# A change to a kernel

A Trainium2 kernel in raw Bass. Each change is traced through the code before it is run; then its result is given, and at the end why.

## The inputs

From the reference program:

~~~python
D_MODEL = 1024
BATCH = 1
SEQ = 128
DEPTH = 1
DEC_BATCH = 1
DEC_SEQ = 1024
PAST_LEN = 128
GRID_W = 64
MIX_W = D_MODEL
GLA_WIDTH = 512
GLA_HEADS = 4
GLA_DK = 64
GLA_DV = 128
GLA_LORA = 16
GLA_GATE_NORM = 16.0
GLA_CHUNK = 64
SWA_WIDTH = 512
SWA_HEAD_DIM = 64
SWA_HEADS = 8
SWA_KV_HEADS = 2
SWA_GROUP = 4
WINDOW = 128
ATTN_BLOCK = 128
ROPE_BASE = 10000.0
N_EXPERTS = 64
TOP_K = 8
N_EXPERT_GROUPS = 8
TOPK_GROUPS = 4
EXPERT_FF = 128
SHARED_FF = 256
ROUTED_SCALE = 2.5
EPS = 1e-6
IN_SIZES = (256, 256, 512, 512, 32, 512, 128, 128)
IN_COLS = 2336
kernel_name = "hybrid_gla_swa_moe_diffusion_step"
_drawn_inputs = setup_inputs
def setup_inputs(seed: int = 0) -> dict:
    key = jax.random.key(seed)
    ks = jax.random.split(key, 32)
    L, D = DEPTH, D_MODEL
    def nrm(k, shape, scale):
        return jax.random.normal(k, shape, jnp.float32) * scale
    return {
        "x_prompt": nrm(ks[0], (BATCH, SEQ, D), 1.0),
        "x_sample": nrm(ks[1], (DEC_BATCH, DEC_SEQ, D), 1.0),
        "c": nrm(ks[2], (DEC_BATCH, D), 1.0),
        "cache_swa_k": nrm(ks[3], (DEC_BATCH, L, PAST_LEN, SWA_KV_HEADS, SWA_HEAD_DIM), 1.0),
        "cache_swa_v": nrm(ks[4], (DEC_BATCH, L, PAST_LEN, SWA_KV_HEADS, SWA_HEAD_DIM), 1.0),
        "state_gla_fwd": nrm(ks[5], (DEC_BATCH, L, GLA_HEADS, GLA_DK, GLA_DV), 0.5),
        "state_gla_bwd": nrm(ks[6], (DEC_BATCH, L, GLA_HEADS, GLA_DK, GLA_DV), 0.5),
        "c_ctx": nrm(ks[7], (D,), 1.0),
        "w_ada": nrm(ks[8], (L, D, 6 * D), 0.5 * D ** -0.5),
        "b_ada": nrm(ks[9], (L, 6 * D), 0.02),
        "norm_attn_g": 1.0 + nrm(ks[10], (L, D), 0.05),
        "norm_ffn_g": 1.0 + nrm(ks[11], (L, D), 0.05),
        "w_in": nrm(ks[12], (L, D, IN_COLS), D ** -0.5),
        "gla_wa_f": nrm(ks[13], (L, GLA_LORA, GLA_HEADS * GLA_DK), GLA_LORA ** -0.5),
        "gla_ba_f": nrm(ks[14], (L, GLA_HEADS * GLA_DK), 0.1),
        "gla_wa_b": nrm(ks[15], (L, GLA_LORA, GLA_HEADS * GLA_DK), GLA_LORA ** -0.5),
        "gla_ba_b": nrm(ks[16], (L, GLA_HEADS * GLA_DK), 0.1),
        "gla_norm_g": 1.0 + nrm(ks[17], (L, GLA_DV), 0.05),
        "swa_sink": nrm(ks[18], (L, SWA_HEADS), 0.5),
        "w_out": nrm(ks[19], (L, MIX_W, D), MIX_W ** -0.5),
        "router_w": nrm(ks[20], (L, D, N_EXPERTS), D ** -0.5),
        "router_bias": nrm(ks[21], (L, N_EXPERTS), 0.01),
        "exp_w_gate": nrm(ks[22], (L, N_EXPERTS, D, EXPERT_FF), D ** -0.5),
        "exp_w_up": nrm(ks[23], (L, N_EXPERTS, D, EXPERT_FF), D ** -0.5),
        "exp_w_down": nrm(ks[24], (L, N_EXPERTS, EXPERT_FF, D), EXPERT_FF ** -0.5),
        "sh_w_gate": nrm(ks[25], (L, D, SHARED_FF), D ** -0.5),
        "sh_w_up": nrm(ks[26], (L, D, SHARED_FF), D ** -0.5),
        "sh_w_down": nrm(ks[27], (L, SHARED_FF, D), SHARED_FF ** -0.5),
        "final_norm_g": 1.0 + nrm(ks[28], (D,), 0.05),
    }
def setup_inputs(seed=0):
    import zlib
    import numpy as np
    out = dict(_drawn_inputs(seed))
    spreads = {}
    factors = {'state_gla_fwd': 8.0, 'state_gla_bwd': 8.0, 'gla_norm_g': 2.678, 'swa_sink': 8.0}
    for name, (base, spread) in spreads.items():
        noise = np.random.default_rng([zlib.crc32(name.encode()), seed]).standard_normal(out[name].shape)
        drawn = base * np.exp(spread * noise) if base else spread * noise
        out[name] = jnp.asarray(drawn.astype(out[name].dtype))
    for name, factor in factors.items():
        out[name] = (out[name] * factor).astype(out[name].dtype)
    return out
~~~

## The kernel

This version passes the check below. Parts that the changes do not touch are left out, as marked.

~~~python
from contextlib import ExitStack
import concourse.bass as bass
from concourse import mybir
F32 = mybir.dt.float32
BF16 = mybir.dt.bfloat16
I32 = mybir.dt.int32
ALU = mybir.AluOpType
ACT = mybir.ActivationFunctionType
AX = mybir.AxisListType
P = 128
D = 1024
KD = D // P
NT = 9
T = NT * P
# ... lines 15 to 17 left out
FF = 128
FS = 256
NE = 64
TOPK = 8
# ... lines 22 to 27 left out
def project(nc, dram, keep):
    with ExitStack() as ctx:
        def sb(name, shape, dt=F32):
            return ctx.enter_context(nc.sbuf_tensor(name, shape, dt))
        def sem(name):
            return nc.alloc_semaphore(name)
# ... lines 34 to 50 left out
        ssq = sb("ssq", [P, NT])
        std = sb("std", [P, NT])
        rstd = sb("rstd", [P, NT])
        hT = keep["hT"]
# ... lines 55 to 91 left out
        def source(k):
            kind, _, t = outs[k]
# ... lines 94 to 158 left out
        def _(pe):
# ... lines 160 to 220 left out
            for kk in range(4, len(outs)):
                kind, m, t = outs[kk]
# ... lines 223 to 251 left out
        def _(act):
# ... lines 253 to 286 left out
            def evac(k):
                kind, m, t = outs[k]
# ... lines 289 to 316 left out
        def _(dve):
# ... lines 318 to 370 left out
            def evac(k):
                kind, m, t = outs[k]
# ... lines 373 to 404 left out
def linear_attention(nc, dram, keep):
    with ExitStack() as ctx:
        def sb(name, shape, dt=F32):
            return ctx.enter_context(nc.sbuf_tensor(name, shape, dt))
        def ps(name, shape):
            return ctx.enter_context(nc.psum_tensor(name, shape, F32))
        def sem(name):
            return nc.alloc_semaphore(name)
# ... lines 413 to 419 left out
        FILL = [("vg", half, t) for g in (1, 2) for half in range(2) for t in range(g * G, g * G + G)]
# ... lines 421 to 427 left out
        wab, mask, S0, hT = keep["wab"], keep["gla_mask"], keep["S0"], keep["hT"]
# ... lines 429 to 510 left out
        def _(pe):
            filled = [0]
            def fill(n):
                for k in range(filled[0], min(filled[0] + n, NF)):
                    kind, half, t = FILL[k]
# ... lines 516 to 636 left out
        def _(act):
            nc.scalar.preload_act_table_set("natural_log_exp_and_others")
            steps = [0]
            def step(ins):
                steps[0] += 1
                ins.then_inc(act_step, 1)
                act.wait_ge(act_step, steps[0])
# ... lines 644 to 654 left out
            def factors(u):
# ... lines 656 to 673 left out
                whole, part, sign = (FQI, FKS, -c) if m < 2 else (FKS, FQI, c)
# ... lines 675 to 685 left out
            def keep_fill(upto):
                for k in range(kept[0], min(upto, NF)):
                    kind, half, t = FILL[k]
                    act.wait_ge(fill_done, k + 1)
                    src, cols = fill_bank(k), slice(half * 256, half * 256 + 256)
# ... lines 691 to 752 left out
        def _(dve):
            steps = [0]
            def step(ins):
                steps[0] += 1
                ins.then_inc(dve_step, 1)
                dve.wait_ge(dve_step, steps[0])
# ... lines 759 to 804 left out
            def keep_scores(u):
# ... lines 806 to 809 left out
                sel = mask[:, m // 2, :].unsqueeze(1).to_broadcast([P, 2, P])
# ... lines 811 to 860 left out
def window_attention(nc, dram, keep):
    with ExitStack() as ctx:
        def sb(name, shape, dt=F32):
            return ctx.enter_context(nc.sbuf_tensor(name, shape, dt))
        def ps(name, shape):
            return ctx.enter_context(nc.psum_tensor(name, shape, F32))
        def sem(name):
            return nc.alloc_semaphore(name)
        NH, HD = 8, 64
        ITEMS, RING, FIRST = 8, 3, 16
# ... lines 871 to 925 left out
        def values(slot, g):
            cols = slice(P + g * HD, P + g * HD + HD)
# ... lines 928 to 1154 left out
        def _(dve):
# ... lines 1156 to 1160 left out
            def step(ins):
                steps[0] += 1
                ins.then_inc(step_done, 1)
                dve.wait_ge(step_done, steps[0])
# ... lines 1165 to 1187 left out
            def finish(t):
# ... lines 1189 to 1192 left out
                dve.tensor_tensor(keep["qs"][:, t, :].rearrange("p (h d) -> p h d", d=HD),
                                  ps_o[t % 2][:].rearrange("p (h d) -> p h d", d=HD),
                                  rden[:, t, :].unsqueeze(2).to_broadcast([P, NH, HD]), ALU.mult).then_inc(att_done, 1)
# ... lines 1196 to 1219 left out
HALF = P // 2
NBMAX = 104
TAB = NBMAX + 4
# ... lines 1223 to 1229 stand in the diff
            return ctx.enter_context(nc.sbuf_tensor(name, shape, dt))
        def ps(name, shape):
            return ctx.enter_context(nc.psum_tensor(name, shape, F32))
        def sem(name):
            return nc.alloc_semaphore(name)
        GE = 8
        wf = keep["w"][:].rearrange("p s n -> p (s n)")
        wof = wf[:, KD * T:KD * (T + D)]
# ... lines 1238 to 1243 left out
        h2 = [sb(f"h2_{i}", [P, D]) for i in range(2)]
        ssq = sb("ssq2", [P, NT])
        lnm = sb("lnm2", [P, NT])
        rstd = sb("rstd2", [P, NT])
        rb = sb("rb", [P, NE])
        before = sb("before", [P, GE * GE])
# ... lines 1250 to 1253 left out
        iota = sb("iota", [P, P])
        rcol = sb("route_cols", [P, NT + 4])
        tokp1, spare, shift, blk = rcol[:, 0:NT], rcol[:, NT:NT + 1], rcol[:, NT + 1:NT + 2], rcol[:, NT + 2:NT + 4]
        sc = sb("r_sc", [P, NE])
        sel = sb("r_sel", [P, NE])
# ... lines 1259 to 1261 left out
        cm2 = sb("r_cm2", [P, GE, GE])
        rank = sb("r_rank", [P, GE])
# ... lines 1264 to 1274 stand in the diff
        start = rof[:, 3 * NE:4 * NE]
        ebc = rof[:, 4 * NE:6 * NE].rearrange("p (c e) -> p c e", c=2)
        slot = rof[:, 1024:1024 + NT * NE].rearrange("p (t e) -> p t e", e=NE)
        s8, r8, b8 = (rof[:, 2048 + i * 128:2048 + i * 128 + NT * TOPK].rearrange("p (t k) -> p t k", k=TOPK) for i in range(3))
        s8i, r8i = (rof[:, 2560 + i * 128:2560 + i * 128 + NT * TOPK].bitcast(I32).rearrange("p (t k) -> p t k", k=TOPK) for i in range(2))
        ebf = sb("r_ebf", [P, 2])
# ... lines 1281 to 1289 stand in the diff
        t6 = [mixT[i].rearrange("p j n -> p (j n)") for i in range(2)]
        ps_t = ps("ps_t4", [P, 2, 512])
        ps_o = ps("ps_o4", [P, 2, 512])
        ps_h = ps("ps_h4", [P, 2, 512])
# ... lines 1294 to 1296 left out
        ps_tab = ps_r[:, 64:64 + 2 * TAB].rearrange("p (v b) -> p v b", v=2)
# ... lines 1298 to 1300 left out
        tab_written, first_w, first_x, gi_made = sem("tab_written"), sem("first_w_in"), sem("first_x_in"), sem("first_gi")
# ... lines 1302 to 1305 left out
        r_done, exp_done, h2_out = sem("r_done"), sem("exp4_done"), [sem(f"h2_out{i}") for i in range(2)]
        const_in, wgu_in, wd_in = sem("r_const_in"), sem("wgu_in"), sem("wd_in")
# ... lines 1308 to 1314 stand in the diff
        block = ctx.enter_context(nc.Block())
        @block.sync
        def _(sp):
            for j in range(KD):
                sp.dma_start(wo[:, j, :], dram["w_out"][j * P:(j + 1) * P, :]).then_inc(w_in[j], 16)
            def load_rows(w, s):
                dst = rows[:, w, :, :] if w < 3 else g2rows[:]
                sp.dma_start(dst.rearrange("p c n -> p (c n)"),
                             dram["mod_rows"][0:1, s * 2 * D:(s + 1) * 2 * D].to_broadcast([P, 2 * D])).then_inc(rows_in[w], 16)
            def load_x(t):
                sp.dma_start(keep["x1"][:, t, :], dram["x"](t)).then_inc(x_in[t], 16)
# ... lines 1326 to 1333 left out
            sp.dma_start(rb[:], dram["router_bias"].to_broadcast([P, NE])).then_inc(const_in, 16)
            sp.dma_start(before[:], dram["before"].to_broadcast([P, GE * GE])).then_inc(const_in, 16)
            sp.dma_start(upperf[:], dram["upper"]).then_inc(const_in, 16)
            sp.dma_start(iota[:], dram["iota"].to_broadcast([P, P])).then_inc(const_in, 16)
# ... lines 1338 to 1355 stand in the diff
            def turn_mix(t):
# ... lines 1357 to 1394 left out
            def gate_up(t):
                if t == 0:
                    pe.wait_ge(wgu_in, 32)
                    pe.wait_ge(mixT_act, NT)
                    pe.wait_ge(mixT_dve, NT)
                if t >= 2:
                    pe.wait_ge(h_done, t - 1)
                if t == NT - 1:
                    pe.wait_ge(h2T_act, NT)
                    pe.wait_ge(h2T_dve, NT)
                for j in range(KD):
                    last = pe.matmul(ps_t[:, t % 2, :].rearrange("p (k f) -> p k f", k=2), keep["h2T"][:, j, t * P:(t + 1) * P],
                                     wgu[:, :, j * FS:(j + 1) * FS], start=(j == 0), stop=(j == KD - 1))
                last.then_inc(gu_done, 1)
            def turn_hid(t):
                pe.wait_ge(h_done, t + 1)
                if t >= 1:
                    pe.wait_ge(hT_kept, t)
                for k in range(2):
                    last = pe.transpose(ps_s[:, k * P:(k + 1) * P], h_sh[t % 2][:, k * P:(k + 1) * P], keep["ident"][:])
                last.then_inc(hT_done, 1)
            def down(t):
                pe.wait_ge(hT_kept, t + 1)
# ... lines 1418 to 1420 left out
                elif t < NT - 1:
                    pe.wait_ge(t_done, t)
                else:
                    pe.wait_ge(eb_kept, 1)
                for q in range(2):
# ... lines 1426 to 1432 stand in the diff
                    out = ps_n[t // 8][:, (t % 8) * NE:(t % 8 + 1) * NE]
# ... lines 1434 to 1437 left out
                    last = pe.matmul(ps_n[1][:, NE:2 * NE], ones[:], Mb[:, s, :], start=(s == 0), stop=(s == NT - 1))
# ... lines 1439 to 1445 stand in the diff
                last.then_inc(tab_done, 1)
            turn_mix(0)
            for t in range(NT):
# ... lines 1449 to 1451 left out
                if t >= 2:
# ... lines 1453 to 1460 stand in the diff
            gate_up(2)
# ... lines 1462 to 1465 left out
            gate_up(3)
            for t in range(4, NT):
                turn_hid(t - 2)
                down(t - 3)
                gate_up(t)
                if t == 5:
                    pe.wait_ge(eb_done, 1)
                    for c in range(2):
                        last = pe.matmul(ps_e[:, c, :], ebf[:, c:c + 1], keep["ident"][:], start=True, stop=True)
                    last.then_inc(eb_turned, 1)
# ... lines 1476 to 1484 stand in the diff
        @block.scalar
        def _(act):
# ... lines 1487 to 1492 left out
            def square(t):
                act.wait_ge(x1_done, t + 1)
                act.activation(h2[t % 2][:], keep["x1"][:, t, :], ACT.Square, accum_out=ssq[:, t:t + 1]).then_inc(ssq_done, 1)
                act.wait_ge(ssq_done, t + 1)
                act.activation(lnm[:, t:t + 1], ssq[:, t:t + 1], ACT.Ln, scale=1.0 / D, bias=keep["eps"][:]).then_inc(ln_done, 1)
                act.wait_ge(ln_done, t + 1)
                act.activation(rstd[:, t:t + 1], lnm[:, t:t + 1], ACT.Exp, scale=-0.5).then_inc(rstd_done, 1)
# ... lines 1500 to 1503 left out
            def logit_exp(t):
                act.wait_ge(r_done, t + 1)
                act.activation(gate[:, t, :], ps_r[:, 0:NE], ACT.Exp, scale=-1.0).then_inc(exp_done, 1)
            def silu(t):
# ... lines 1508 to 1510 left out
                act.activation(s_sh[t % 2], ps_t[:, t % 2, 0:FS], ACT.Silu).then_inc(silu_done, 1)
            def keep_hid(t):
                act.wait_ge(hT_done, t + 1)
                if t >= 2:
                    act.wait_ge(down_done, t - 1)
                act.activation(hT_sh[t % 2], ps_s, ACT.Copy).then_inc(hT_kept, 1)
# ... lines 1517 to 1533 left out
            for t in range(3, NT):
                silu(t)
# ... lines 1536 to 1538 left out
        def _(pool):
            pool.wait_ge(rows_in[2], 16)
# ... lines 1541 to 1581 stand in the diff
            steps = [0]
            def step(ins):
                steps[0] += 1
                ins.then_inc(dve_step, 1)
                dve.wait_ge(dve_step, steps[0])
# ... lines 1587 to 1591 left out
            def residual(t):
# ... lines 1593 to 1596 left out
                if t >= 2:
                    dve.wait_ge(h2_out[t % 2], 16 * (t // 2))
                    dve.wait_ge(h2T_done, t - 1)
                dve.tensor_tensor(h2[t % 2][:], ps_o[:].rearrange("p n k -> p (n k)"), rows[:, 0, c, :], ALU.mult).then_inc(gx_done, 1)
                dve.wait_ge(gx_done, t + 1)
                dve.wait_ge(x_in[t], 16)
                dve.tensor_tensor(keep["x1"][:, t, :], keep["x1"][:, t, :], h2[t % 2][:], ALU.add).then_inc(x1_done, 1)
# ... lines 1604 to 1607 left out
                dve.scalar_tensor_tensor(out=h2[t % 2][:], in0=keep["x1"][:, t, :], scalar=rstd[:, t:t + 1],
                                         in1=rows[:, 1, cond_of(t), :], op0=ALU.mult, op1=ALU.mult).then_inc(sc_done, 1)
            def h_half(t):
                dve.wait_ge(h2T_done, t + 1)
                dve.tensor_copy(keep["h2T"][:, 4:8, t * P:(t + 1) * P],
                                ps_h[:, 1, :].rearrange("p (j t) -> p j t", j=4)).then_inc(h2T_dve, 1)
            def pick(t):
                dve.wait_ge(exp_done, t + 1)
                if t == 0:
                    dve.wait_ge(const_in, 80)
# ... lines 1618 to 1638 left out
                sel3 = sel[:].rearrange("p (g e) -> p g e", g=GE)
# ... lines 1640 to 1642 left out
                step(dve.max(best[:], sel[:]))
                step(dve.match_replace(m, best[:], sel[:], -3e38))
# ... lines 1645 to 1659 stand in the diff
                    dve.wait_ge(hT_done, t - 1)
                dve.tensor_tensor(h_sh[t % 2], s_sh[t % 2], ps_t[:, t % 2, FS:2 * FS], ALU.mult).then_inc(h_done, 1)
            def keep_shared(t):
                dve.wait_ge(down_done, t + 1)
                if t == 0:
                    dve.wait_ge(rows_in[3], 16)
                if t >= 2:
                    dve.wait_ge(x_done, t - 1)
                dve.tensor_tensor(t6[t % 2], down_bank(t)[:].rearrange("p n k -> p (n k)"), keep["g2"][:, cond_of(t), :], ALU.mult).then_inc(t_done, 1)
            def slots():
# ... lines 1670 to 1684 left out
                dve.tensor_scalar(b8, s8, -1.0, None, ALU.add)
                step(dve.tensor_scalar(s8i, s8, -1.0, None, ALU.add))
                step(dve.tensor_scalar(r8i, s8i, P - 1, None, ALU.bitwise_and))
                step(dve.tensor_copy(r8, r8i))
                step(dve.tensor_tensor(b8, b8, r8, ALU.subtract))
                step(dve.tensor_scalar(b8, b8, 1.0 / P, None, ALU.mult))
# ... lines 1691 to 1700 stand in the diff
                step(last)
                step(dve.tensor_reduce(ebf[:], ebc, AX.X, ALU.add))
                dve.tensor_scalar(ebf[:], ebf[:], float(NE - 1), None, ALU.min).then_inc(eb_done, 1)
                dve.tensor_scalar(pairs[:], inc[0:1, :], 1.0, None, ALU.add)
                step(dve.tensor_scalar(lasti[:], inc[0:1, NE - 1:NE], 7.0, None, ALU.add))
                dve.tensor_scalar(keep["bend"][:, 0:NE], pairs[:], 1, None, ALU.logical_shift_right)
# ... lines 1707 to 1710 left out
                dve.tensor_copy(keep["bend"][:, NE:NE + 2], lastf[:, 1:3])
# ... lines 1712 to 1714 left out
            def write_table():
# ... lines 1716 to 1726 stand in the diff
                    mix_half(t + 1)
# ... lines 1728 to 1740 left out
            keep_shared(0)
            places(0)
            hidden(3)
            keep_shared(1)
            places(1)
# ... lines 1746 to 1765 stand in the diff
            dram["exp_w_down"].rearrange("(e p) n -> e p n", p=P))
def experts(nc, dram, keep):
    with ExitStack() as ctx:
        def sb(name, shape, dt=F32):
            return ctx.enter_context(nc.sbuf_tensor(name, shape, dt))
        def ps(name, shape):
            return ctx.enter_context(nc.psum_tensor(name, shape, F32))
        def sem(name):
            return nc.alloc_semaphore(name)
        AHEAD = 4
        FOURS = NBMAX // 4
        w = keep["w"]
# ... lines 1778 to 1789 stand in the diff
        ps_g = [ps(f"ps_g5_{i}", [P, 512]) for i in range(2)]
        ps_h = ps("ps_h5", [P, 512])
        ps_y = ps("ps_y5", [P, D])
# ... lines 1793 to 1805 stand in the diff
        w_ready = sem("w_ready")
# ... lines 1807 to 1810 left out
        xT_done, xT_act, xT_dve = sem("xT5_done"), sem("xT5_act"), sem("xT5_dve")
# ... lines 1812 to 1817 stand in the diff
            sem("std7_done"), sem("rstd7_done"), sem("out7_done"))
        stored, all_down = sem("stored"), sem("all_down")
        def fours(eng, body):
            blocks = eng.value_load(keep["bend"][0:1, NE - 1:NE], min_val=NE // 2, max_val=NBMAX)
# ... lines 1822 to 1827 left out
        def first(i):
            return isinstance(i, int)
        def expert_of(eng, b, half):
            return eng.value_load(keep["bexp"][0:1, bass.ds(b * 2 + half, 1)], min_val=0, max_val=NE - 1)
        block = ctx.enter_context(nc.Block())
        @block.sync
        def _(sp):
# ... lines 1835 to 1843 left out
            def replace(o, i, wait=True):
                if wait:
                    last = sp.value_load(keep["bend"][0:1, bass.ds(o * NW + (i - 1), 1)], min_val=0, max_val=NBMAX)
                    sp.wait_ge(down_done, last)
# ... lines 1848 to 1871 left out
            sp.wait_ge(down_done, last + 1)
# ... lines 1873 to 1883 left out
            sp.dma_start(fg, dram["final_g"].to_broadcast([P, D])).then_inc(fg_in, 16)
# ... lines 1885 to 1890 left out
            for t in range(NT):
                sp.wait_ge(out_done, t + 1)
                sp.dma_start(dram["y_out"](t), keep["x1"][:, t, :]).then_inc(stored, 16)
            sp.wait_ge(stored, 16 * NT)
        @block.gpsimd
        def _(pool):
            def gather(k, b):
                pool.tensor_copy(gi[k][:], keep["tab"][:, b, 0:1]).then_inc(gi_done, 1)
                pool.wait_ge(gi_done, b + 1 - X_EARLY)
                pool.sem_inc(passed, 1)
# ... lines 1901 to 1911 stand in the diff
                        pool.wait_ge(y_out[k], i * 16)
                        pool.sem_inc(passed, 1)
                    if not (first(i) and k < 2):
                        pool.wait_ge(y_out[(k + 2) % 4], (i + k // 2) * 16)
                        pool.sem_inc(passed, 1)
                    pool.tensor_copy(si[k][:], keep["tab"][:, b, 1:2]).then_inc(si_done, 1)
# ... lines 1918 to 1925 left out
            for k in range(4):
                pool.wait_ge(x_in[k], before + (16 if k < X_EARLY else 32))
        @block.tensor
        def _(pe):
# ... lines 1930 to 1937 left out
            def down(par, b, slot):
                pe.wait_ge(hT_kept, b + 1)
                pe.wait_ge(own_d_done, b + 1)
                for n in range(2):
                    cols = slice(n * 512, (n + 1) * 512)
                    pe.matmul(ps_y[0:HALF, cols], hT[par][:, 0:HALF], w[:, slot * 3 + 2, cols], start=True, stop=True)
                    last = pe.matmul(ps_y[HALF:P, cols], hT[par][:, HALF:P], own_d[:, cols], start=True, stop=True)
# ... lines 1945 to 1951 stand in the diff
                for k in range(4):
                    b, par = i * 4 + k, k % 2
                    e = expert_of(pe, b, 0)
                    slot = e % NW
                    if not (first(i) and k == 0):
# ... lines 1957 to 1960 left out
                    pe.wait_ge(xT_dve, b + 1)
# ... lines 1962 to 1985 left out
            def add_early(t):
# ... lines 1987 to 1996 stand in the diff
                    pe.wait_ge(sum_in[t % NB][i], 16 * (t // NB + 1))
                    up = pe.matmul(ps_high[t % 3], keep["ident"][:], sums[:, t % NB, i, H:D], start=(i == 1), stop=(i == 3))
                    if i == 3:
                        up.then_inc(high_done, 1)
                    low = pe.matmul(ps_low[t % 3], keep["ident"][:], sums[:, t % NB, i, 0:H], start=False, stop=(i == 3))
                low.then_inc(low_done, 1)
        def move_x(eng, copy, done, half, par, b, wait):
            eng.wait_ge(xT_done, b + 1)
            if wait:
                eng.wait_ge(gu_done, b - 1)
            copy(xT[par][:, half * 512:(half + 1) * 512], ps_x[:, half * 512:(half + 1) * 512]).then_inc(done, 1)
        def move_y(eng, copy, done, half, k, b, n):
            eng.wait_ge(down_done, b + 1)
            if n is not None:
                eng.wait_ge(y_out[k], n)
            copy(y[k][:, half * 512:(half + 1) * 512], ps_y[:, half * 512:(half + 1) * 512]).then_inc(done, 1)
# ... lines 2013 to 2017 left out
        def _(act):
            nc.scalar.preload_act_table_set("silu_and_others")
            def copy(out, in_):
                return act.activation(out, in_, ACT.Copy)
            move_x(act, copy, xT_act, 0, 0, 0, False)
            def own_down(b, wait):
                e = expert_of(act, b, 1)
                act.wait_ge(w_ready, e + 1)
                if wait:
                    act.wait_ge(down_done, b)
                copy(own_d[:], w[:, (e % NW) * 3 + 2, :]).then_inc(own_d_done, 1)
            def body(i):
                for k in range(4):
                    b, par = i * 4 + k, k % 2
# ... lines 2032 to 2045 stand in the diff
            nc.scalar.preload_act_table_set("sqrt_and_others")
            for t in range(NT):
                act.wait_ge(x_done, t + 1)
                if t >= 1:
                    act.wait_ge(ssq_done, t)
                act.activation(junk, keep["x1"][:, t, :], ACT.Square, accum_out=ssq[:, t:t + 1]).then_inc(ssq_done, 1)
                act.wait_ge(ssq_done, t + 1)
# ... lines 2053 to 2076 stand in the diff
            move_y(dve, dve.tensor_copy, y_dve, 1, 3, last, before)
            def pair(t):
# ... lines 2079 to 2082 left out
            def total(t):
                s = sums[:, t % NB, :, H:D]
                g2 = keep["g2"][:, cond_of(t), :]
# ... lines 2086 to 2091 left out
                dve.tensor_tensor(r[t % 2][:, H:D], r[t % 2][:, H:D], g2[:, H:D], ALU.mult).then_inc(g_done, 1)
                dve.wait_ge(g_done, 2 * t + 2)
                dve.tensor_tensor(keep["x1"][:, t, :], keep["x1"][:, t, :], r[t % 2], ALU.add).then_inc(x_done, 1)
            def norm(t):
# ... lines 2096 to 2098 left out
                dve.reciprocal(rstd[:, t:t + 1], std[:, t:t + 1]).then_inc(rstd_done, 1)
                dve.wait_ge(rstd_done, t + 1)
                dve.scalar_tensor_tensor(out=keep["x1"][:, t, :], in0=keep["x1"][:, t, :], scalar=rstd[:, t:t + 1], in1=fg,
                                         op0=ALU.mult, op1=ALU.mult).then_inc(out_done, 1)
# ... lines 2103 to 2111 left out
def program(nc, dram):
    with ExitStack() as ctx:
        def sb(name, shape, dt=F32):
            return ctx.enter_context(nc.sbuf_tensor(name, shape, dt))
        keep = {
            "ident": sb("ident", [P, P]),
            "eps": sb("eps", [P, 1]),
            "vcol": sb("vcol", [P, V_ROWS]),
            "mod": sb("mod", [P, 16, 2]),
            "condT": sb("condT", [P, KD, 2]),
            "fold": sb("fold", [P, 2]),
        }
# ... lines 2124 to 2130 stand in the diff
                build(nc, dram, keep)
        with ExitStack() as mixer:
            def sb(name, shape, dt=F32):
                return mixer.enter_context(nc.sbuf_tensor(name, shape, dt))
            keep["mix"] = sb("mix", [P, 2 * NT * 512])
            keep["gg"] = keep["mix"][:, 0:NT * 512].rearrange("p (t n) -> p t n", n=512)
            keep["qs"] = keep["mix"][:, NT * 512:].rearrange("p (t n) -> p t n", n=512)
            with ExitStack() as inner:
                def sb(name, shape, dt=F32):
                    return inner.enter_context(nc.sbuf_tensor(name, shape, dt))
# ... lines 2141 to 2150 left out
                with nc.sbuf_tensor("hT", [P, KD, T], F32) as hT, nc.sbuf_tensor("late", [P, 2 * KD * 256], F32) as late:
                    keep["hT"], keep["late"] = hT, late
                    keep["late_half"] = lambda half: late[:, half * KD * 256:(half + 1) * KD * 256].rearrange("p (j n) -> p j n", n=256)
                    stage(project)
                    stage(linear_attention)
                stage(window_attention)
# ... lines 2157 to 2165 stand in the diff
                with nc.sbuf_tensor("w_exp", [P, NW * 3, D], F32) as w:
                    keep["w"] = w
                    keep["h2T"] = w[:].rearrange("p s n -> p (s n)")[:, 0:KD * T].rearrange("p (j t) -> p j t", t=T)
                    stage(out_and_route)
                    stage(experts)
def rope_table():
# ... lines 2172 to 2175 left out
    table = np.zeros((8 * P, 2, 2, 2, quarter), np.float32)
# ... lines 2177 to 2182 left out
def route_columns():
    import numpy as np
    slot = np.arange(P)
    cols = [t * P + slot + 1 for t in range(NT)]
# ... lines 2187 to 2223 left out
    dram = {n: nc.dram_tensor("in_" + n, x.shape, mybir.dt.from_np(x.dtype), kind="ExternalInput").ap() for n, x in host.items()}
    dram["x"] = lambda t: dram["xp"] if t == 0 else dram["xs"][(t - 1) * P:t * P, :]
    for n, s in outs:
        dram[n] = nc.dram_tensor("out_" + n, s, F32, kind="ExternalOutput").ap()
# ... lines 2228 to 2232 left out
~~~

## The check

Each version is built for the chip and then run in the instruction-level simulator with its race detector on. The run must end, and the outputs must be finite and agree with the reference within bounds. A version can fail by a data race, a semaphore race, a deadlock, NaN or inf, wrong values, a read of memory that it has not written, or a refusal by the build. The simulator fills memory that was never written with NaN and refuses most reads of bytes that still belong to an earlier tile.

## Change 1, to the kernel above

~~~diff
--- before.py
+++ after.py
@@ -1223,7 +1223,12 @@
 SUM_ROWS = T + P
 NOWHERE = 1 << 20
 NW = 8
-W_EARLY = X_EARLY = 3
+W_EARLY = 3
+X_EARLY = 2
+XW = D + NE
+X_AT = 6 * D
+SMALL_AT = X_AT + 2 * XW
+BEND_AT = SMALL_AT + 6 * FF
 def out_and_route(nc, dram, keep):
     with ExitStack() as ctx:
         def sb(name, shape, dt=F32):
@@ -1264,11 +1269,9 @@
         gm = sb("r_gm", [P, GE])
         best = sb("r_best", [P, TOPK])
         wsum = sb("r_wsum", [P, 1])
-        eq = sb("r_eq", [P, TOPK, NE])
         M = sb("r_M", [P, NT, NE])
         Mb = sb("r_Mb", [P, NT, NE], BF16)
         gate = sb("r_gate", [P, NT, NE])
-        g8 = sb("r_g8", [P, NT, TOPK])
         nbi = rof[:, 0:NE].bitcast(I32)
         nb = rof[:, NE:2 * NE]
         inc = rof[:, 2 * NE:3 * NE]
@@ -1281,9 +1284,10 @@
         lasti = sb("r_lasti", [1, 1], I32)
         pairs = sb("r_pairs", [1, NE], I32)
         lastf = sb("r_lastf", [1, 3])
-        place = [wof[:, i * 1024:(i + 1) * 1024].rearrange("p (k r) -> p k r", r=P) for i in range(2)]
-        entry = [wof[:, 2048 + i * 2048:2048 + i * 2048 + 2 * TOPK * TAB].rearrange("p (k v b) -> p k v b", v=2, b=TAB) for i in range(2)]
+        place = [wof[:, i * 512:(i + 1) * 512].bitcast(BF16).rearrange("p (k r) -> p k r", r=P) for i in range(2)]
+        entry = [wof[:, 2048 + i * 1024:2048 + i * 1024 + TOPK * TAB].bitcast(BF16).rearrange("p (k v b) -> p k v b", v=2, b=TAB) for i in range(2)]
         empty = wof[:, 6144:6144 + TAB]
+        whole = wof[:, 6144 + TAB:6144 + 2 * TAB]
         s_sh, h_sh, hT_sh = ([wof[:, 6400 + (2 * k + i) * FS:6400 + (2 * k + i + 1) * FS] for i in range(2)] for k in range(3))
         wgu = keep["mix"][:, 0:2 * KD * FS].rearrange("p (k n) -> p k n", k=2)
         wd = keep["mix"][:, 2 * KD * FS:2 * KD * FS + 2 * D].rearrange("p (k n) -> p k n", k=2)
@@ -1308,7 +1312,8 @@
         gu_done, silu_done, h_done, hT_done, hT_kept = sem("gu6"), sem("silu6"), sem("h6"), sem("hT6"), sem("hTk6")
         down_done, t_done, x_done = sem("down6"), sem("t6_done"), sem("x6_done")
         m_done, rank_done, eb_done, eb_turned = sem("M_done"), sem("rank_done"), sem("eb_done"), sem("eb_turned")
-        place_done, entry_step, entry_done, tab_done = sem("place_done"), sem("entry_step"), sem("entry_done"), sem("tab_done")
+        place_done, entry_step, tab_done = sem("place_done"), sem("entry_step"), sem("tab_done")
+        gate_done, gate_out, x_late = sem("gate_done"), sem("gate_out"), sem("x6_late")
         eb_kept = sem("eb_kept")
         def down_bank(t):
             return ps_h if t == NT - 1 else ps_o
@@ -1338,18 +1343,21 @@
             sp.dma_start(rcol[:], dram["route_cols"]).then_inc(const_in, 16)
             for t in range(NT):
                 sp.wait_ge(h2_done, t + 1)
-                sp.dma_start(dram["h2"][t * P:(t + 1) * P, :], h2[t % 2][:]).then_inc(h2_out[t % 2], 16)
+                sp.dma_start(dram["h2"][t * P:(t + 1) * P, 0:D], h2[t % 2][:]).then_inc(h2_out[t % 2], 16)
                 if t == NT - 3:
                     sp.wait_ge(mixT_done, NT)
                     sp.dma_start(wgu[:, 0, :], dram["sh_w_gate"].rearrange("(p j) f -> p (j f)", j=KD)).then_inc(wgu_in, 16)
                     sp.dma_start(wgu[:, 1, :], dram["sh_w_up"].rearrange("(p j) f -> p (j f)", j=KD)).then_inc(wgu_in, 16)
                     sp.dma_start(wd, dram["sh_w_down"].rearrange("(k p) n -> p k n", p=P)).then_inc(wd_in, 16)
+            sp.wait_ge(gate_done, NT)
+            sp.dma_start(dram["h2"].rearrange("(t p) n -> p t n", p=P)[:, :, D:XW], gate[:]).then_inc(gate_out, 16)
             sp.wait_ge(gu_done, NT)
             for e in range(W_EARLY):
                 for k, w in enumerate(expert_weights(dram)):
                     sp.dma_start(keep["w"][:, 3 * e + k, :], w[e, :, :]).then_inc(first_w, 16)
             sp.wait_ge(h2_out[0], 16 * 5)
             sp.wait_ge(h2_out[1], 16 * 4)
+            sp.wait_ge(gate_out, 16)
             sp.wait_ge(first_w, 48 * W_EARLY)
         @block.tensor
         def _(pe):
@@ -1426,7 +1434,8 @@
                     for k in range(2):
                         last = pe.matmul(down_bank(t)[:, q, :], hT_sh[t % 2][:, k * P:(k + 1) * P],
                                          wd[:, k, q * 512:(q + 1) * 512], start=(k == 0), stop=(k == 1))
-                last.then_inc(down_done, 1)
+                    if t == NT - 1 or q == 1:
+                        last.then_inc(down_done, 1)
             def ranks():
                 pe.wait_ge(m_done, NT)
                 for t in range(NT):
@@ -1439,7 +1448,6 @@
                 last.then_inc(rank_done, 1)
             def table(t):
                 pe.wait_ge(place_done, t + 1)
-                pe.wait_ge(entry_done, t + 1)
                 for k in range(TOPK):
                     last = pe.matmul(ps_tab, place[t % 2][:, k, :], entry[t % 2][:, k, :, :],
                                      start=(t == 0 and k == 0), stop=(t == NT - 1 and k == TOPK - 1))
@@ -1453,8 +1461,8 @@
                     logits(t - 2)
                 if t >= 1:
                     turn_h(t - 1)
+            gate_up(0)
             logits(NT - 2)
-            gate_up(0)
             turn_h(NT - 1)
             gate_up(1)
             logits(NT - 1)
@@ -1476,9 +1484,9 @@
                 if t < NT - 1:
                     table(2 * t - 8)
                     table(2 * t - 7)
+            table(NT - 1)
             turn_hid(NT - 2)
             down(NT - 3)
-            table(NT - 1)
             turn_hid(NT - 1)
             down(NT - 2)
             down(NT - 1)
@@ -1541,41 +1549,23 @@
             for t in range(NT):
                 pool.wait_ge(sc_done, t + 1)
                 pool.tensor_tensor(h2[t % 2][:], h2[t % 2][:], rows[:, 2, cond_of(t), :], ALU.add).then_inc(h2_done, 1)
-            def entries(t):
-                v = entry[t % 2]
-                pool.wait_ge(place_done, t + 1)
-                pool.tensor_tensor(v[:, :, 1, :], v[:, :, 0, :], g8[:, t, :].unsqueeze(2).to_broadcast([P, TOPK, TAB]),
-                                   ALU.mult).then_inc(entry_step, 1)
-                pool.wait_ge(entry_step, t + 1)
-                pool.tensor_tensor(v[:, :, 0, :], v[:, :, 0, :], tokp1[:, t:t + 1].unsqueeze(2).to_broadcast([P, TOPK, TAB]),
-                                   ALU.mult).then_inc(entry_done, 1)
             def gather(k):
                 pool.tensor_copy(keep["gi"][k][:], keep["tab"][:, k, 0:1]).then_inc(gi_made, 1)
                 pool.wait_ge(gi_made, k + 1)
-                pool.indirect_dma_start(out=keep["mix"][:, (6 + k) * D:(7 + k) * D], out_offset=None, in_=dram["h2"],
+                pool.indirect_dma_start(out=keep["mix"][:, X_AT + k * XW:X_AT + (k + 1) * XW], out_offset=None, in_=dram["h2"],
                                         in_offset=bass.IndirectOffsetOnAxis(ap=keep["gi"][k][:], axis=0),
                                         bounds_check=T - 1, oob_is_err=False).then_inc(first_x, 16)
             def add_shared(t):
                 pool.wait_ge(t_done, t + 1)
                 pool.tensor_tensor(keep["x1"][:, t, :], keep["x1"][:, t, :], t6[t % 2], ALU.add).then_inc(x_done, 1)
-            pool.wait_ge(const_in, 80)
-            entries(0)
-            add_shared(0)
-            entries(1)
-            add_shared(1)
-            for t in range(2, NT - 1):
-                entries(t)
-                if t % 2:
-                    add_shared(t // 2 + 1)
-            entries(NT - 1)
-            add_shared(NT - 4)
-            add_shared(NT - 3)
+            for t in range(NT - 3):
+                add_shared(t)
             pool.wait_ge(tab_written, 1)
             pool.wait_ge(h2_out[0], 16 * 5)
             pool.wait_ge(h2_out[1], 16 * 4)
+            pool.wait_ge(gate_out, 16)
             for k in range(X_EARLY):
                 gather(k)
-            add_shared(NT - 2)
             pool.wait_ge(first_x, 16 * X_EARLY)
         @block.vector
         def _(dve):
@@ -1645,15 +1635,9 @@
                 step(dve.tensor_tensor(m, m, sel[:], ALU.not_equal))
                 dve.tensor_copy(Mb[:, t, :], m).then_inc(m_done, 1)
                 step(dve.tensor_tensor(e, sc[:], m, ALU.mult))
-                dve.tensor_tensor(sel[:], m, iota[:, 1:NE + 1], ALU.mult)
                 step(dve.tensor_reduce(wsum[:], e, AX.X, ALU.add))
                 step(dve.reciprocal(wsum[:], wsum[:]))
-                dve.max(best[:], sel[:])
-                step(dve.tensor_scalar(e, e, wsum[:], 2.5, ALU.mult, ALU.mult))
-                step(dve.tensor_tensor(eq[:], sel[:].unsqueeze(1).to_broadcast([P, TOPK, NE]),
-                                       best[:].unsqueeze(2).to_broadcast([P, TOPK, NE]), ALU.is_equal))
-                step(dve.tensor_tensor(eq[:], eq[:], e.unsqueeze(1).to_broadcast([P, TOPK, NE]), ALU.mult))
-                step(dve.tensor_reduce(g8[:, t, :], eq[:], AX.X, ALU.add))
+                dve.tensor_scalar(e, e, wsum[:], 2.5, ALU.mult, ALU.mult).then_inc(gate_done, 1)
             def hidden(t):
                 dve.wait_ge(silu_done, t + 1)
                 if t >= 2:
@@ -1691,10 +1675,15 @@
             def places(t):
                 if t >= 2:
                     dve.wait_ge(tab_done, t - 1)
-                dve.tensor_tensor(entry[t % 2][:, :, 0, :], iota[:, 0:TAB].unsqueeze(1).to_broadcast([P, TOPK, TAB]),
-                                  b8[:, t, :].unsqueeze(2).to_broadcast([P, TOPK, TAB]), ALU.is_equal)
+                v = entry[t % 2]
+                dve.tensor_tensor(v[:, :, 1, :], iota[:, 0:TAB].unsqueeze(1).to_broadcast([P, TOPK, TAB]),
+                                  b8[:, t, :].unsqueeze(2).to_broadcast([P, TOPK, TAB]), ALU.is_equal).then_inc(entry_step, 1)
                 dve.tensor_tensor(place[t % 2], iota[:].unsqueeze(1).to_broadcast([P, TOPK, P]),
-                                  r8[:, t, :].unsqueeze(2).to_broadcast([P, TOPK, P]), ALU.is_equal).then_inc(place_done, 1)
+                                  r8[:, t, :].unsqueeze(2).to_broadcast([P, TOPK, P]), ALU.is_equal)
+                dve.wait_ge(entry_step, 2 * t + 1)
+                dve.tensor_scalar(v[:, :, 0, :], v[:, :, 1, :], tokp1[:, 0:1], None, ALU.mult).then_inc(entry_step, 1)
+                dve.wait_ge(entry_step, 2 * t + 2)
+                dve.tensor_scalar(v[:, :, 1, :], v[:, :, 1, :], float(t), None, ALU.mult).then_inc(place_done, 1)
             def block_experts():
                 for c in range(2):
                     last = dve.tensor_scalar(ebc[:, c, :], inc, blk[:, c:c + 1], None, ALU.is_le)
@@ -1716,11 +1705,13 @@
                 tab = keep["tab"]
                 dve.wait_ge(tab_done, NT)
                 token = ps_tab[:, 0, :]
+                step(dve.tensor_scalar(whole, ps_tab[:, 1, :], float(P), None, ALU.mult))
+                step(dve.tensor_tensor(whole, whole, token, ALU.add))
+                token = whole
                 step(dve.tensor_scalar(empty, token, 0.0, float(NOWHERE), ALU.is_equal, ALU.mult))
                 step(dve.scalar_tensor_tensor(out=tab[:, :, 0], in0=empty, scalar=-1.0, in1=token, op0=ALU.add, op1=ALU.add))
                 step(dve.tensor_scalar(empty, token, 0.0, spare, ALU.is_equal, ALU.mult))
-                step(dve.scalar_tensor_tensor(out=tab[:, :, 1], in0=empty, scalar=shift, in1=token, op0=ALU.add, op1=ALU.add))
-                dve.tensor_copy(tab[:, :, 2].bitcast(F32), ps_tab[:, 1, :]).then_inc(tab_written, 1)
+                dve.scalar_tensor_tensor(out=tab[:, :, 1], in0=empty, scalar=shift, in1=token, op0=ALU.add, op1=ALU.add).then_inc(tab_written, 1)
             mix_half(0)
             for t in range(NT):
                 if t + 1 < NT:
@@ -1746,20 +1737,25 @@
             block_experts()
             for t in range(4, NT - 1):
                 hidden(t)
-                keep_shared(t - 2)
+                places(2 * t - 6)
                 if t < NT - 2:
-                    places(2 * t - 6)
                     places(2 * t - 5)
                 if t == 5:
                     keep_block_experts()
-            places(NT - 1)
-            keep_shared(NT - 3)
+                keep_shared(t - 2)
             hidden(NT - 1)
             write_table()
-            keep_shared(NT - 2)
-            keep_shared(NT - 1)
-            dve.wait_ge(t_done, NT)
-            dve.tensor_tensor(keep["x1"][:, NT - 1, :], keep["x1"][:, NT - 1, :], t6[(NT - 1) % 2], ALU.add)
+            for t in (NT - 3, NT - 2):
+                keep_shared(t)
+                dve.wait_ge(t_done, t + 1)
+                dve.tensor_tensor(keep["x1"][:, t, :], keep["x1"][:, t, :], t6[t % 2], ALU.add).then_inc(x_late, 1)
+            dve.wait_ge(x_late, 1)
+            for q in range(2):
+                cols = slice(q * 512, (q + 1) * 512)
+                dve.wait_ge(down_done, NT + q)
+                dve.tensor_tensor(t6[0][:, cols], ps_h[:, q, :], keep["g2"][:, 1, cols], ALU.mult).then_inc(t_done, 1)
+                dve.wait_ge(t_done, NT + q)
+                dve.tensor_tensor(keep["x1"][:, NT - 1, cols], keep["x1"][:, NT - 1, cols], t6[0][:, cols], ALU.add)
 def expert_weights(dram):
     return (dram["exp_w_gate"].rearrange("(e p j) f -> e p (j f)", p=P, j=KD),
             dram["exp_w_up"].rearrange("(e p j) f -> e p (j f)", p=P, j=KD),
@@ -1778,12 +1774,11 @@
         buf = keep["mix"]
         y = [buf[:, i * D:(i + 1) * D] for i in range(4)]
         xT = [buf[:, (4 + i) * D:(5 + i) * D] for i in range(2)]
-        x = [buf[:, (6 + i) * D:(7 + i) * D] for i in range(3)] + [sb("x5_3", [P, D])[:]]
+        x = [buf[:, X_AT + i * XW:X_AT + (i + 1) * XW] for i in range(X_EARLY)] + [sb(f"x5_{i}", [P, XW])[:] for i in range(X_EARLY, 4)]
         gi = keep["gi"]
         si = [sb(f"scatter_row{i}", [P, 1], I32) for i in range(4)]
-        s = [sb(f"silu{i}", [P, FF]) for i in range(2)]
-        h = [sb(f"hid{i}", [P, FF]) for i in range(2)]
-        hT = [sb(f"hidT{i}", [P, P]) for i in range(2)]
+        s, h, hT = ([buf[:, SMALL_AT + (2 * k + i) * FF:SMALL_AT + (2 * k + i + 1) * FF] for i in range(2)] for k in range(3))
+        g = [buf[:, BEND_AT + NE + 2 + i:BEND_AT + NE + 3 + i] for i in range(2)]
         own_gu = [sb(f"own_gu{i}", [P, 2, D]) for i in range(2)]
         own_d = sb("own_d", [P, D])
         ps_x = ps("ps_x5", [P, D])
@@ -1793,13 +1788,12 @@
         H = D // 2
         NS = 4
         NB = 3 * NW // NS
-        FIRST = 3
+        FIRST = 4
+        OPEN = 3
         sums = w[:].rearrange("p (t s) n -> p t s n", s=NS)
         r = [own_gu[0][:, i, :] for i in range(2)]
         junk, fg = own_gu[1][:, 0, :], own_gu[1][:, 1, :]
-        ssq = sb("ssq7", [P, NT])
-        std = sb("std7", [P, NT])
-        rstd = sb("rstd7", [P, NT])
+        ssq, std, rstd = (buf[:, BEND_AT + NE + 4 + i * NT:BEND_AT + NE + 4 + (i + 1) * NT] for i in range(3))
         ps_low = [ps_g[0][:], ps_g[1][:], ps_h[:]]
         ps_high = [ps_x[:, 0:H], ps_x[:, H:D], ps("ps_high7", [P, H])[:]]
         w_in = [sem(f"w_in{i}") for i in range(NW)]
@@ -1812,6 +1806,7 @@
         gu_done, silu_done, h_done, hT_done, hT_kept = sem("gu_done"), sem("silu_done"), sem("h_done"), sem("hT_done"), sem("hT_kept")
         down_done, y_act, y_dve = sem("down_done"), sem("y_act"), sem("y_dve")
         own_gu_done, own_d_done = sem("own_gu_done"), sem("own_d_done")
+        gate_kept, x_clear = sem("gate_kept"), sem("x_cleared")
         sum_in, fg_in = [[sem(f"sum_in{t}_{i}") for i in range(NS)] for t in range(NB)], sem("fg_in")
         low_done, high_done, pair_done, g_done, x_done, ssq_done, std_done, rstd_done, out_done = (
             sem("low7_done"), sem("high7_done"), sem("pair7_done"), sem("g7_done"), sem("x7_done"), sem("ssq7_done"),
@@ -1901,11 +1896,15 @@
                 pool.indirect_dma_start(out=x[k], out_offset=None, in_=dram["h2"],
                                         in_offset=bass.IndirectOffsetOnAxis(ap=gi[k][:], axis=0),
                                         bounds_check=T - 1, oob_is_err=False).then_inc(x_in[k], 16)
-            gather(X_EARLY, X_EARLY)
+            for k in range(X_EARLY, 4):
+                pool.memset(x[k], 0.0).then_inc(x_clear, 1)
+                pool.wait_ge(x_clear, k + 1 - X_EARLY)
+                gather(k, k)
             def body(i):
                 for k in range(4):
                     b = i * 4 + k
                     pool.wait_ge(xT_done, b + 1)
+                    pool.wait_ge(gate_kept, b + 1)
                     pool.sem_inc(passed, 1)
                     gather(k, b + 4)
                     if not first(i):
@@ -1945,7 +1944,7 @@
                 last.then_inc(down_done, 1)
             def turn_h(par, b):
                 pe.wait_ge(h_done, b + 1)
-                pe.transpose(ps_h[:, 0:P], h[par][:], keep["ident"][:]).then_inc(hT_done, 1)
+                pe.transpose(ps_h[:, 0:P], h[par], keep["ident"][:]).then_inc(hT_done, 1)
             turn_x(0, 0, 0)
             def body(i):
                 former = None if first(i) else expert_of(pe, i * 4 - 1, 0)
@@ -1987,10 +1986,10 @@
                 for i in (0, 2):
                     pe.wait_ge(sum_in[t % NB][i], 16 * (t // NB + 1))
                     pe.matmul(ps_low[t % 3], keep["ident"][:], sums[:, t % NB, i, 0:H], start=(i == 0), stop=False)
-            for t in range(FIRST):
+            for t in range(OPEN):
                 add_early(t)
             for t in range(NT):
-                if t >= FIRST:
+                if t >= OPEN:
                     pe.wait_ge(g_done, 2 * (t - 2))
                     add_early(t)
                 for i in (1, 3):
@@ -2032,14 +2031,14 @@
                     act.wait_ge(gu_done, b + 1)
                     if not (first(i) and k < 2):
                         act.wait_ge(h_done, b - 1)
-                    act.activation(s[par][:], ps_g[par][:, 0:FF], ACT.Silu).then_inc(silu_done, 1)
+                    act.activation(s[par], ps_g[par][:, 0:FF], ACT.Silu).then_inc(silu_done, 1)
                     move_x(act, copy, xT_act, 0, 1 - par, b + 1, not (first(i) and k == 0))
                     if not (first(i) and k == 0):
                         move_y(act, copy, y_act, 0, (k + 3) % 4, b - 1, stores_before(i, k))
                     act.wait_ge(hT_done, b + 1)
                     if not (first(i) and k < 2):
                         act.wait_ge(down_done, b - 1)
-                    copy(hT[par][:], ps_h[:, 0:P]).then_inc(hT_kept, 1)
+                    copy(hT[par], ps_h[:, 0:P]).then_inc(hT_kept, 1)
                     own_down(b, not (first(i) and k == 0))
             last, before = fours(act, body)
             move_y(act, copy, y_act, 0, 3, last, before)
@@ -2053,24 +2052,32 @@
                 act.activation(std[:, t:t + 1], ssq[:, t:t + 1], ACT.Sqrt, scale=1.0 / D, bias=keep["eps"][:]).then_inc(std_done, 1)
         @block.vector
         def _(dve):
-            move_x(dve, dve.tensor_copy, xT_dve, 1, 0, 0, False)
             def own_gate_up(par, b, wait):
                 e = expert_of(dve, b, 1)
                 dve.wait_ge(w_ready, e + 1)
                 if wait:
                     dve.wait_ge(gu_done, b - 1)
                 dve.tensor_copy(own_gu[par][:], w[:, bass.ds((e % NW) * 3, 2), :]).then_inc(own_gu_done, 1)
-            own_gate_up(0, 0, False)
+                return e
+            def keep_gates(par, k, b, e):
+                e0 = expert_of(dve, b, 0)
+                dve.tensor_copy(g[par][0:HALF, :], x[k][0:HALF, bass.ds(e0 + D, 1)])
+                dve.tensor_copy(g[par][HALF:P, :], x[k][HALF:P, bass.ds(e + D, 1)]).then_inc(gate_kept, 1)
+            e = own_gate_up(0, 0, False)
+            move_x(dve, dve.tensor_copy, xT_dve, 1, 0, 0, False)
+            keep_gates(0, 0, 0, e)
             def body(i):
                 for k in range(4):
                     b, par = i * 4 + k, k % 2
-                    own_gate_up(1 - par, b + 1, not (first(i) and k == 0))
+                    e = own_gate_up(1 - par, b + 1, not (first(i) and k == 0))
                     dve.wait_ge(silu_done, b + 1)
+                    dve.wait_ge(gate_kept, b + 1)
                     if not (first(i) and k < 2):
                         dve.wait_ge(hT_done, b - 1)
-                    dve.scalar_tensor_tensor(out=h[par][:], in0=s[par][:], scalar=keep["tab"][:, b, 2:3].bitcast(F32),
+                    dve.scalar_tensor_tensor(out=h[par], in0=s[par], scalar=g[par],
                                              in1=ps_g[par][:, FF:2 * FF], op0=ALU.mult, op1=ALU.mult).then_inc(h_done, 1)
                     move_x(dve, dve.tensor_copy, xT_dve, 1, 1 - par, b + 1, not (first(i) and k == 0))
+                    keep_gates(1 - par, (k + 1) % 4, b + 1, e)
                     if not (first(i) and k == 0):
                         move_y(dve, dve.tensor_copy, y_dve, 1, (k + 3) % 4, b - 1, stores_before(i, k))
             last, before = fours(dve, body)
@@ -2124,7 +2131,7 @@
         dram["gg_rows"] = nc.dram_tensor("gg_rows", (T, 512), F32, kind="Internal").ap()
         dram["qs_rows"] = nc.dram_tensor("qs_rows", (T, 512), F32, kind="Internal").ap()
         dram["mod_rows"] = nc.dram_tensor("mod_rows", (1, 8 * D), F32, kind="Internal").ap()
-        dram["h2"] = nc.dram_tensor("h2_rows", (T, D), F32, kind="Internal").ap()
+        dram["h2"] = nc.dram_tensor("h2_rows", (T, D + NE), F32, kind="Internal").ap()
         dram["y"] = [nc.dram_tensor(f"sum_rows{i}", (2 * SUM_ROWS, D), F32, kind="Internal").ap() for i in range(2)]
         def stage(build):
             with nc.cleanup_on_exit():
@@ -2157,9 +2164,9 @@
             with ExitStack() as late:
                 def sb(name, shape, dt=F32):
                     return late.enter_context(nc.sbuf_tensor(name, shape, dt))
-                keep["tab"] = sb("tab", [P, TAB, 4], I32)
+                keep["tab"] = sb("tab", [P, TAB, 2], I32)
                 keep["bexp"] = sb("bexp", [1, 2 * P], I32)
-                keep["bend"] = sb("bend", [1, NE + 2], I32)
+                keep["bend"] = keep["mix"][0:1, BEND_AT:BEND_AT + NE + 2].bitcast(I32)
                 keep["g2"] = sb("g2_rows", [P, 2, D])
                 keep["x1"] = sb("x1", [P, NT, D])
                 keep["gi"] = [sb(f"gather_row{i}", [P, 1], I32) for i in range(4)]
~~~

### Trace

1. Hunks in order.
- Constants: X_EARLY 3 to 2; XW=1088, X_AT=6144, SMALL_AT=8320, BEND_AT=9088.
- `eq` and `g8` go. `place` and `entry` become bf16 views of `wof`; `whole` is new.
- `entry_done` goes; `gate_done`, `gate_out`, `x_late` are new.
- sp: h2 rows go to columns 0:D, `gate` to D:XW.
- PE: `down` increments twice at t=8; `gate_up(0)` precedes `logits(7)`; `table(8)` precedes `turn_hid(7)`.
- Pool: entries go; adds only for t 0..5; two gathers.
- DVE: `pick` is shorter, `places` builds entries, `write_table` recombines, tail adds tiles 6 to 8.
- experts: `x`, `s`, `h`, `hT`, `ssq` move and `g` is new; FIRST=4, OPEN=3; memset before gathers; `keep_gates`, `gate_kept`.
- program: `h2` is 1088 wide, `tab` has 2 columns, `bend` lies in `mix`.

2. Layout of `mix`, 2*9*512 = 9216 columns. x: 6144..7232 and 7232..8320. The six small buffers: 8320..9088. `bend`: 9088..9154. `g`: 9154 and 9155. ssq/std/rstd: 9156..9183. Everything fits, disjoint from y (0..4096) and xT (4096..6144). In the routing stage `wgu` and `wd` end at 6144, and the gathers end at 8320, below `bend`. `bend` is written in `block_experts()`, after PE has taken every mix tile (`gate_up(0)` waits for `mixT_act` and `mixT_dve` at NT, and `hidden(3)` is behind it). No live mix data is hit.

3. Layout of `wof`. `place`: 512 fp32 = 1024 bf16 = 8*128 each, at 0 and 512. `entry`: 864 fp32 = 1728 bf16 = 8*2*108, at 2048 and 3072. `empty` 6144..6252, `whole` 6252..6360, `s_sh` from 6400. No overlap. W_EARLY=3 fills 9 slots, 9216 columns, exactly KD*T where `wof` starts.

4. Are bf16 table values exact? Plane 0 is one-hot times `tokp1[:, 0:1]`, which `route_cols` gives as slot+1, 1..128. Plane 1 is one-hot times t, 0..8. Both are exact in bf16, as is `place`, and accumulation is fp32. `whole` = 128*plane1 + plane0 = t*128+p+1, the old token value; an empty slot stays 0. The add takes only one PSUM input, and each step is waited on. The two matmul operands share a dtype.

5. Order inside `places(t)`: first write increments `entry_step` to 2t+1, waited before plane 0 reads it; plane 0 gives 2t+2, waited before plane 1 is overwritten. Calls run 0, 1, then t=4: 2,3; t=5: 4,5; t=6: 6,7; t=7: 8, so the counts match. `place` has no increment of its own, but the increment on `place_done` belongs to a later instruction of the same FIFO engine, issued after two waits. Reuse is held by `tab_done` >= t-1. PE needs only `place_done`, since pool no longer writes entries.

6. Deadlock walk. PE t=4: `turn_hid(2)`, `down(1)` (t_done 1), `gate_up(4)`, `table(0)`, `table(1)` (place_done 2, given before the DVE loop). DVE t=4: `hidden(4)`, `places(2)` needs tab_done 1, `places(3)` needs 2, then `keep_shared(2)` needs `down(2)` from PE t=5, which needs h_done 4 and t_done 2. All are met.
PE t=7: `table(6)`, `table(7)` need place_done 8, given in DVE t=6 before `keep_shared(4)`.
PE t=8: `down(5)` needs t_done 5 from `keep_shared(4)`; `gate_up(8)` needs h_done 7. Then `table(8)` needs place_done 9: DVE t=7 does `hidden(7)`, then `places(8)` with tab_done 7. `keep_shared(5)` needs down(5), done. `write_table` needs tab_done 9, before any late `turn_hid`. `down(6)` needs t_done 6; `down(7)` needs t_done 7 from `keep_shared(6)` after `write_table`. No cycle.

7. Does `gate_up(0)` before `logits(7)` block? `wgu_in` needs h2_done 7 and mixT_done 9. The condition that `turn_h(7)`, issued in the loop, already demands covers tile 7's h2. The loads therefore do not depend on `logits(7)`. Tile 0 of h2T was consumed by `logits(0)` earlier.

8. Tail. `down_done` reaches 9 after bank q=0 of `ps_h`, 10 after q=1; DVE waits 9 and 10. Reading bank 0 while PE writes bank 1 is allowed, since the PSUM page of the Trainium skill sets collisions by bank and quadrant. `t_done` is 7, 8, then 9, 10, as waited. Pool's adds give x_done 6; `keep_shared(7)` asks 6, `keep_shared(6)` asks 5. Tile 8's t6[0] write follows `x_late` >= 1, the tile 6 read. `cond_of(8)` is 1.

9. Late PE transposes beside `write_table`'s PSUM reads: could `ps_s` share the table bank? Its definition is left out. The earlier order also ran `turn_hid(8)` after `table(8)`, released by `hidden(8)` just before `write_table`, so that overlap is not new in kind. Nothing printed shows a collision.

10. Gates. `pick` ends with the in-place scale of `e` incrementing `gate_done`; `e`'s definition is left out, and `logit_exp` writing `gate[:, t, :]` fits it. sp waits NT, then stores `gate` as [P, NT, NE] into columns 1024..1088. Pool waits `gate_out` 16 before gathering. The DMA page asks exactly this full completion count. The width of 1088 matches `x` at both gathers.

11. `keep_gates`. Lower half reads column D+e0, upper D+e, at most 1087. The x data is ready because `move_x` has waited xT_done b+1, which follows PE's read. Pool waits `gate_kept` >= b+1 before refilling x[k]; block 0's copy precedes the body, block b+1's lies in body b. The product for b waits gate_kept b+1 before using `g[par]`. The gather for b+1 was made at b-3, so no cycle. The swap of `own_gate_up(0)` with `move_x` waits only on `w_ready`.

12. Pool counts. Memset k=2 waits x_clear 1, k=3 waits 2. gather(2,2) waits gi_done 1, gather(3,3) 2, body gather b+4 waits b+3, which is the count. Skipped rows are finite: x[2], x[3] are zeroed, x[0], x[1] hold old mix. Their gate may be nonzero now, but an h row affects only its own output row, sent to a spare row. The closing x_in wait uses X_EARLY; PE's own x_in wait is left out.

13. Space in experts. mix 36864, w 98304, own_gu 16384, own_d 4096, x5 8704, x1 36864, g2 8192, tab 864, bexp 1024, gi and si 32, ident 512, eps 4, mod 128, condT 64, fold 8: 212044 bytes plus vcol. The usable size is about 212,800. That leaves about 800 bytes; vcol at up to 128 rows takes 512, and 32-byte rounding of the ten small tensors about 276. It fits under that assumption, though V_ROWS is not printed. Growth is 300 bytes.

14. FIRST=4 reaches only left-out lines of sp and DVE; NB=6 buffers exceed 4, and PE keeps 3 through OPEN.

15. No fault was found. The riskiest new access is DVE's read of the gate column in x[k] against the next gather, closed by `pool.wait_ge(gate_kept, b + 1)`. Remaining doubt: the tight space, FIRST's hidden use, dynamic slices of views. Forecast: the version should pass.

Verdict before the run: it passes the check (chance of passing: 80 in 100).

### Result

The version passed the check. It also gave the right result on a Trainium2 chip.

## Why change 1 passed

A near version failed with a semaphore race:

~~~text
SemaphoreRace: DVE (I-7359) waits for semaphore $155 x6_done >= 6, which can be met by Pool (I-6591) (incremented it to 6) and also by DVE (I-7356) (incremented it to 7): on hardware the wait may pass after either.
~~~

From that version to this one:

~~~diff
--- before.py
+++ after.py
@@ -1314,5 +1314,5 @@
         m_done, rank_done, eb_done, eb_turned = sem("M_done"), sem("rank_done"), sem("eb_done"), sem("eb_turned")
         place_done, entry_step, tab_done = sem("place_done"), sem("entry_step"), sem("tab_done")
-        gate_done, gate_out = sem("gate_done"), sem("gate_out")
+        gate_done, gate_out, x_late = sem("gate_done"), sem("gate_out"), sem("x6_late")
         eb_kept = sem("eb_kept")
         def down_bank(t):
@@ -1749,6 +1749,6 @@
                 keep_shared(t)
                 dve.wait_ge(t_done, t + 1)
-                dve.tensor_tensor(keep["x1"][:, t, :], keep["x1"][:, t, :], t6[t % 2], ALU.add).then_inc(x_done, 1)
-            dve.wait_ge(x_done, NT - 2)
+                dve.tensor_tensor(keep["x1"][:, t, :], keep["x1"][:, t, :], t6[t % 2], ALU.add).then_inc(x_late, 1)
+            dve.wait_ge(x_late, 1)
             for q in range(2):
                 cols = slice(q * 512, (q + 1) * 512)
~~~

The easiest place to break is the reuse of `t6` at the tail. Pool adds tiles 0 to 5, so `x_done` ends at 6. `keep_shared(7)` overwrites `t6[1]`, last read by Pool's add of tile 5, which is the sixth increment. Its guard is `dve.wait_ge(x_done, t - 1)`, a wait for 6. That guard proves the read is over only if every other increment of `x_done` is ordered after the wait or after Pool's six.

In the near version DVE's add of tile 6 also increments `x_done`, just before `keep_shared(7)`. Five Pool increments plus that one also make 6, while Pool may still be reading `t6[1]`. The message names this wait: `x6_done >= 6`, met by Pool (I-6591) or by DVE (I-7356).

Here DVE's late adds use `.then_inc(x_late, 1)`. All six increments of `x_done` are Pool's again, so 6 means that tile 5's add has completed. `x_late` has one producer too: DVE adds tile 6, then tile 7, so `dve.wait_ge(x_late, 1)` covers the tile 6 read of `t6[0]` before tile 8's product overwrites it.

The rule, that a wait must not be reachable by another engine's increment that nothing orders after the increments it counts, comes from the message. The counts come from the code. Actual corruption on a chip in the near version is not run.

The trace in hindsight. The forecast was right. Step 8 decided it: "Pool's adds give x_done 6; `keep_shared(7)` asks 6, `keep_shared(6)` asks 5", and tile 8's write follows `x_late` >= 1. It did not spell out that a second, unordered producer on `x_done` would break this. The recount agrees, including 212044 bytes and growth of 300.

Step 9 leaned on the left-out definition of `ps_s`, step 10 on the left-out `e`, step 13 on an assumed rounding and an unprinted V_ROWS, and step 14 on left-out uses of `FIRST`. The simulator pass and the correct chip result settle that the kernel fits and that the dynamic slices build. They show no fault from `FIRST` or the late transposes, though neither run proves every schedule.

To carry over. When work moves from one engine to another, list every engine that increments each semaphore it touches, and check that each remaining wait's count can be reached only by the completions that the wait stands for.
